# A change to a kernel

A Trainium2 kernel in Tile. Each change is traced through the code before it is run; then its result is given, and at the end why.

## The inputs

From the reference program:

~~~python
D_MODEL = 2048
BATCH = 1
SEQ = 1024
DEPTH = 2
D_MIX = D_MODEL
EPS = 1e-6
SWA_HEAD_DIM = 64
SWA_HEADS = D_MIX // 2 // SWA_HEAD_DIM
SWA_KV_HEADS = 4
SWA_GROUP = SWA_HEADS // SWA_KV_HEADS
SWA_WIDTH = SWA_HEADS * SWA_HEAD_DIM
SWA_KV_WIDTH = SWA_KV_HEADS * SWA_HEAD_DIM
WINDOW = 128
ROT_DIM = SWA_HEAD_DIM // 4
ROPE_THETA = 500000.0
SG_WIDTH = D_MIX // 4
SG_GROUPS = 8
SG_GROUP_DIM = SG_WIDTH // SG_GROUPS
SG_CHUNK = 128
GLA_HEADS = 4
GLA_WIDTH = D_MIX // 4
GLA_DV = GLA_WIDTH // GLA_HEADS
GLA_DK = GLA_DV // 2
GLA_KEY_WIDTH = GLA_HEADS * GLA_DK
GLA_GATE_RANK = 16
GLA_GATE_TAU = 16.0
GLA_CHUNK = 64
IN_SIZES = (SWA_WIDTH, SWA_KV_WIDTH, SWA_KV_WIDTH,
            SG_WIDTH, SG_WIDTH,
            GLA_KEY_WIDTH, GLA_KEY_WIDTH, GLA_WIDTH,
            GLA_GATE_RANK,
            D_MIX)
IN_PROJ_WIDTH = SWA_WIDTH + 2 * SWA_KV_WIDTH + 2 * SG_WIDTH + 2 * GLA_KEY_WIDTH + GLA_WIDTH + GLA_GATE_RANK + D_MIX
_drawn_inputs = setup_inputs
def setup_inputs(seed: int = 0) -> dict:
    key = jax.random.key(seed)
    ks = jax.random.split(key, 17)
    nrm = jax.random.normal
    f32 = jnp.float32
    x = nrm(ks[0], (BATCH, SEQ, D_MODEL), f32)
    c = nrm(ks[1], (BATCH, D_MODEL), f32)
    positions = jax.random.randint(ks[2], (BATCH, 1), 0, 4096, dtype=jnp.int32) + jnp.arange(SEQ, dtype=jnp.int32)[None, :]
    w_mod = nrm(ks[3], (DEPTH, D_MODEL, 3 * D_MODEL), f32) * (0.5 * D_MODEL ** -0.5)
    b_mod = 0.01 * nrm(ks[4], (DEPTH, 3 * D_MODEL), f32)
    g_pre = 1.0 + 0.05 * nrm(ks[5], (DEPTH, D_MODEL), f32)
    g_post = 1.0 + 0.05 * nrm(ks[6], (DEPTH, D_MODEL), f32)
    w_in = nrm(ks[7], (DEPTH, D_MODEL, IN_PROJ_WIDTH), f32) * (D_MODEL ** -0.5)
    w_out = nrm(ks[8], (DEPTH, D_MIX, D_MODEL), f32) * (D_MIX ** -0.5)
    swa_sinks = 0.5 * nrm(ks[9], (DEPTH, SWA_HEADS), f32)
    sg_w = nrm(ks[10], (DEPTH, SG_GROUPS, SG_CHUNK, SG_CHUNK), f32) * (SG_CHUNK ** -0.5)
    sg_b = 1.0 + 0.1 * nrm(ks[11], (DEPTH, SG_GROUPS, SG_CHUNK), f32)
    sg_ln_g = 1.0 + 0.05 * nrm(ks[12], (DEPTH, SG_WIDTH), f32)
    sg_ln_b = 0.02 * nrm(ks[13], (DEPTH, SG_WIDTH), f32)
    gla_w_gate_up = nrm(ks[14], (DEPTH, GLA_GATE_RANK, GLA_KEY_WIDTH), f32) * (GLA_GATE_RANK ** -0.5)
    gla_b_gate = 0.1 * nrm(ks[15], (DEPTH, GLA_KEY_WIDTH), f32)
    gla_norm_g = 1.0 + 0.05 * nrm(ks[16], (DEPTH, GLA_DV), f32)
    return {'x': x, 'c': c, 'positions': positions, 'w_mod': w_mod, 'b_mod': b_mod,
            'g_pre': g_pre, 'g_post': g_post, 'w_in': w_in, 'w_out': w_out, 'swa_sinks': swa_sinks,
            'sg_w': sg_w, 'sg_b': sg_b, 'sg_ln_g': sg_ln_g, 'sg_ln_b': sg_ln_b,
            'gla_w_gate_up': gla_w_gate_up, 'gla_b_gate': gla_b_gate, 'gla_norm_g': gla_norm_g}
def setup_inputs(seed=0):
    import zlib
    import numpy as np
    out = dict(_drawn_inputs(seed))
    spreads = {}
    factors = {'b_mod': 3.028,
     'g_post': 2.672,
     'swa_sinks': 8.0,
     'sg_b': 2.753,
     'sg_ln_g': 7.894,
     'sg_ln_b': 33.546,
     'gla_b_gate': 3.668,
     'gla_norm_g': 3.72}
    for name, (base, spread) in spreads.items():
        noise = np.random.default_rng([zlib.crc32(name.encode()), seed]).standard_normal(out[name].shape)
        drawn = base * np.exp(spread * noise) if base else spread * noise
        out[name] = __import__('jax').numpy.asarray(drawn.astype(out[name].dtype))
    for name, factor in factors.items():
        out[name] = (out[name] * factor).astype(out[name].dtype)
    return out
~~~

## The kernel

This version passes the check below. Parts that the changes do not touch are left out, as marked.

~~~python
from collections import deque
from contextlib import ExitStack
import concourse.bass as bass
import concourse.tile as tile
from concourse import mybir
from concourse.masks import make_identity
from concourse._compat import with_exitstack
F32 = mybir.dt.float32
F32R = mybir.dt.float32r
BF16 = mybir.dt.bfloat16
I32 = mybir.dt.int32
U8 = mybir.dt.uint8
AF = mybir.ActivationFunctionType
ALU = mybir.AluOpType
AX = mybir.AxisListType
PSUM = bass.MemoryType.PSUM
DRAM = bass.MemoryType.DRAM
P = 128
D = 2048
SEQ = 1024
DEPTH = 2
NH = 2
H = SEQ // NH
NT = H // P
NK = D // P
KC = 2
EPS = 1e-6
GROUPS = ("kcq", "q0", "cv", "q1", "zc", "sv", "su", "zb", "za0", "za1")
LAG = {"s": (3, 4), "e": 14, "t": (3, 5)}
GELU_C = 0.7978845608028654
CAP = -640.0
PRIO = 300
WM0 = 9
@with_exitstack
def hybrid_kernel(ctx: ExitStack, tc: tile.TileContext, a, y_out):
    nc = tc.nc
    const = ctx.enter_context(tc.tile_pool(name="const", bufs=1))
    dram = ctx.enter_context(tc.tile_pool(name="dram", bufs=1, space=DRAM))
    act_p = ctx.enter_context(tc.tile_pool(name="act", bufs=16))
    wraw_p = ctx.enter_context(tc.tile_pool(name="wraw", bufs=2))
    whl_p = ctx.enter_context(tc.tile_pool(name="whl", bufs=3))
    t2_p = ctx.enter_context(tc.tile_pool(name="t2", bufs=4))
    sm = ctx.enter_context(tc.tile_pool(name="sm", bufs=2))
    pj = ctx.enter_context(tc.tile_pool(name="pj", bufs=6, space=PSUM))
    mx = ctx.enter_context(tc.tile_pool(name="mx", bufs=2, space=PSUM))
    pools = {}
    V, S, G, PE = nc.vector, nc.scalar, nc.gpsimd, nc.tensor
    def load(out, in_):
        nc.sync.dma_start(out=out, in_=in_)
    def urgent():
        return tc.high_priority(offset=PRIO)
    clock = [0]
    lanes = {}
    def start(name, gen):
        lanes.setdefault(name, [deque(), None, 0])[0].append(gen)
    def step(lane):
        if lane[1] is None:
            if not lane[0]:
                return False
            lane[1] = lane[0].popleft()
        try:
            lane[2] = clock[0] + next(lane[1])
        except StopIteration:
            lane[1] = None
            lane[2] = clock[0]
        return True
    def tick():
        clock[0] += 1
        for lane in lanes.values():
            while (lane[1] is not None or lane[0]) and lane[2] <= clock[0]:
                step(lane)
    def drain(name, until=lambda: False):
        lane = lanes.get(name)
        while lane is not None and not until() and step(lane):
            pass
    def hold(shape=(P, 512), dt=F32):
        return pools["hold"].tile(list(shape), dt, tag="hold", name="hold")
    def t2(shape=(P, 512), dt=F32):
        return t2_p.tile(list(shape), dt, tag="t2", name="t2")
    def junk_tile():
        return sm.tile([P, 512], BF16, tag="junk", name="junk", bufs=1)
    def io_tile():
        return pools["q"].tile([P, 512], F32, tag="q", name="q")
    def mxt():
        return mx.tile([P, 512], F32, tag="mx", name="mx")
    def pjt():
        return pj.tile([P, 512], F32, tag="pj", name="pj")
    def col(n, name):
        return sm.tile([P, n], F32, tag=name, name=name)
    ident = const.tile([P, P], F32, name="ident")
    make_identity(nc, ident)
    ones = const.tile([P, P], F32, name="ones")
    V.memset(ones, 1.0)
    amask = const.tile([P, 2, P], F32, name="amask")
    pmask = const.tile([P, P], U8, name="pmask")
    gmask = const.tile([P, 3, P], U8, name="gmask")
    fcol = const.tile([P, 2], F32, name="fcol")
    load(fcol, a["k_fcol"])
    def rsqrt(out, src, n):
        i = sm.tile([P, n], I32, tag="rq_i", name="rq_i")
        V.tensor_scalar(i, src.bitcast(I32), 1, None, ALU.logical_shift_right)
        V.tensor_scalar(i, i, -1.0, 1597463007.0, ALU.mult, ALU.add)
        yv = i.bitcast(F32)
        for it in range(3):
            w = sm.tile([P, n], F32, tag="rq_w", name="rq_w")
            V.tensor_tensor(w, yv, yv, ALU.mult)
            V.scalar_tensor_tensor(w, w, -0.5, src, ALU.mult, ALU.mult)
            dst = out if it == 2 else sm.tile([P, n], F32, tag="rq_y", name="rq_y")
            V.scalar_tensor_tensor(dst, w, 1.5, yv, ALU.add, ALU.mult)
            yv = dst
    craw = const.tile([P, NK], F32, name="craw")
    load(craw, a["c"])
    sc = const.tile([P, NK], F32, name="sc")
    S.activation(sc, craw, AF.Tanh, scale=0.5)
    V.scalar_tensor_tensor(sc, sc, 1.0, craw, ALU.add, ALU.mult)
    V.tensor_scalar(sc, sc, 0.5, None, ALU.mult)
    cs_d = [[dram.tile([P, H], F32, name=f"cs{h}_{k}") for k in range(2)] for h in range(NH)]
    def rope_tables(h):
        two_pi = 6.283185307179586
        c1 = 6.28125
        c2 = 0.00193500518798828125
        c3 = two_pi - c1 - c2
        magic = 12582912.0
        ang = t2((P, H))
        pi_ = ang.bitcast(I32)
        load(pi_, a["positions"][0:1, h * H:(h + 1) * H].broadcast_to([P, H]))
        V.tensor_copy(ang, pi_)
        V.tensor_scalar(ang, ang, fcol[:, 0:1], None, ALU.mult)
        yield 2
        for k in range(2):
            n = t2((P, H))
            V.tensor_scalar(n, ang, 1.0 / two_pi, 0.25 if k == 0 else 0.0, ALU.mult, ALU.add)
            V.tensor_scalar(n, n, magic, None, ALU.add)
            V.tensor_scalar(n, n, magic, None, ALU.subtract)
            yield 2
            r = t2((P, H))
            V.scalar_tensor_tensor(r, n, -c1, ang, ALU.mult, ALU.add)
            V.scalar_tensor_tensor(r, n, -c2, r, ALU.mult, ALU.add)
            V.scalar_tensor_tensor(r, n, -c3, r, ALU.mult, ALU.add)
            yield 2
            if k == 0:
                V.tensor_scalar(r, r, two_pi / 4, None, ALU.add)
            V.tensor_scalar(r, r, 3.1415925, -3.1415925, ALU.min, ALU.max)
            if k == 1:
                V.tensor_scalar(r, r, fcol[:, 1:2], None, ALU.mult)
            yield 3
            S.activation(r, r, AF.Sin)
            load(cs_d[h][k], r)
            yield 3
    acol = [const.tile([P, NK], F32, name=f"acol{l}") for l in range(DEPTH)]
    bcol = [const.tile([P, NK], F32, name=f"bcol{l}") for l in range(DEPTH)]
    mb = [const.tile([P, 2, NK], F32, name=f"mb{l}") for l in range(DEPTH)]
    gpc = [const.tile([P, NK], F32, name=f"gpc{l}") for l in range(DEPTH)]
    gate_d = [[dram.tile([P, 512], F32, name=f"gate{l}_{n}") for n in range(4)] for l in range(DEPTH)]
    def mod_columns(l, c, acc, partials):
        tp = mxt()
        if partials == P:
            for s in range(4):
                PE.matmul(tp[:, s:s + 1], lhsT=acc[:, s * P:(s + 1) * P], rhs=ones[:, 0:1], start=True, stop=True)
            m = tp[:, 0:4]
        else:
            for s in range(4):
                PE.transpose(tp[:, s * P:(s + 1) * P], acc[:, s * P:(s + 1) * P], ident)
            m = col(4, "mod_m")
            V.tensor_reduce(m, tp.rearrange("p (s r i) -> p s r i", s=4, i=32)[:, :, :, 0], AX.X, ALU.add)
        m = m.rearrange("p (k s) -> p k s", k=2)
        j = slice(2 * c, 2 * c + 2)
        V.tensor_tensor(bcol[l][:, j], m[:, :, 0], mb[l][:, 0, j], ALU.add)
        t = col(2, "mod_t")
        V.tensor_tensor(t, m[:, :, 1], mb[l][:, 1, j], ALU.add)
        V.scalar_tensor_tensor(acol[l][:, j], t, 1.0, gpc[l][:, j], ALU.add, ALU.mult)
    done = set()
    def mod_chunk(l, c):
        acc = pools["ma"].tile([P, 512], F32, tag="ma", name="ma")
        ws = []
        def fetch(k):
            w = pools["wm"].tile([P, 512], F32, tag="wm", name="wm")
            load(w, a["w_mod"][l, c, :, k])
            ws.append(w)
# ... lines 180 to 191 left out
        else:
# ... lines 193 to 200 left out
            V.tensor_tensor(acc, acc, gp, ALU.mult)
            load(gate_d[l][n], acc)
        done.add((l, c))
        yield 2
    rstd = {}
    xsrc = {}
    x1_d = [[dram.tile([4, P, NT, P], F32, name=f"x1_{h}_{n}") for n in range(4)] for h in range(NH)]
    def x_tile(l, h, j):
        return a["x"][h, j] if l == 0 else x1_d[h][j // 4][j % 4]
    def x_row(l, h, n, t):
        src = a["x"][h, 4 * n:4 * n + 4] if l == 0 else x1_d[h][n]
        return src[:, :, t].rearrange("j p c -> p j c")
    def x_stats(h, tile_of):
        ss = sm.tile([P, NT, NK], F32, tag="xss", name="xss", bufs=1)
        for j in range(NK):
            xt = tile_of()
            load(xt, x_tile(0, h, j))
            for t in range(NT):
                junk = junk_tile()
                S.activation(junk[:, 0:P], xt[:, t], AF.Square, accum_out=ss[:, t, j:j + 1])
            yield 4
        finish_stats(0, h, ss)
    def finish_stats(l, h, ss):
        tot = col(NT, "xtot")
        V.tensor_reduce(tot, ss, AX.X, ALU.add)
        V.tensor_scalar(tot, tot, 1.0 / D, EPS, ALU.mult, ALU.add)
        r = const.tile([P, NT], F32, name=f"rstd{l}_{h}")
        rsqrt(r, tot, NT)
        rstd[l, h] = r
    def split(v):
        s = act_p.tile([P, 2, 512], F32R, tag="act", name="act")
        S.copy(s[:, 0], v)
        V.tensor_tensor(s[:, 1], v, s[:, 0].bitcast(F32), ALU.subtract)
        return s
    def h_scale(l, h, xt, eng=V):
        eng.tensor_tensor(xt, xt, rstd[l, h].unsqueeze(2).broadcast_to([P, NT, P]), ALU.mult)
    def h_fill(l, h, j, xt):
        pt = mxt()
        for t in range(NT):
            PE.transpose(pt[:, t * P:(t + 1) * P], xt[:, t], ident)
        v = t2()
        V.tensor_scalar(v, pt, acol[l][:, j:j + 1], bcol[l][:, j:j + 1], ALU.mult, ALU.add)
        return split(v)
    def h_filler_x(h, slots):
        xs = []
        def fetch():
            if len(xs) < NK:
                xt = io_tile()
                load(xt, a["x_f"][len(xs)])
                xs.append(xt)
        for _ in range(3):
            fetch()
        r = hold()
        with urgent():
            diag = t2((P, NT, P))
            for t in range(NT):
                V.tensor_scalar(diag[:, t], ident, rstd[0, h][:, t:t + 1], None, ALU.mult)
            ps = mxt()
            PE.matmul(ps, lhsT=ones, rhs=diag.rearrange("p t c -> p (t c)"), start=True, stop=True)
            S.copy(r, ps)
        def on_k(k):
            with urgent():
                fetch()
                xt = xs[k]
                V.scalar_tensor_tensor(xt, xt, acol[0][:, k:k + 1], r, ALU.mult, ALU.mult)
                b = bcol[0][:, k:k + 1]
                s = act_p.tile([P, 2, 512], F32R, tag="act", name="act")
                S.activation(s[:, 0], xt, AF.Identity, bias=b)
                V.scalar_tensor_tensor(s[:, 1], xt, b, s[:, 0].bitcast(F32), ALU.add, ALU.subtract)
                slots.append(s)
        return on_k
    def h_filler(l, h, slots):
        xs = []
        def fetch():
            if len(xs) < NK:
                xt = io_tile().rearrange("p (t c) -> p t c", t=NT)
                load(xt, x_tile(l, h, len(xs)))
                xs.append(xt)
        for _ in range(3):
            fetch()
        h_scale(l, h, xs[0])
        def on_k(k):
            with urgent():
                fetch()
                if k + 1 < NK:
                    h_scale(l, h, xs[k + 1])
                slots.append(h_fill(l, h, k, xs[k]))
        return on_k
    wsrc = []
# ... lines 290 to 293 left out
    def w_load():
        if wat[0] < len(wsrc):
            src, cols = wsrc[wat[0]]
            wat[0] += 1
            if deep and wat[0] % 2:
                raw = pools["pt"].tile([P, KC, cols], F32, tag="PT", name="wraw2")
            else:
                raw = wraw_p.tile([P, KC, cols], F32, tag="wraw", name="wraw")
            load(raw, src)
            raws.append(raw)
    def w_split():
        if raws:
            raw = raws.popleft()
            hl = whl_p.tile([P, 2] + list(raw.shape[1:]), F32R, tag="whl", name="whl")
            S.copy(hl[:, 0], raw)
            V.tensor_tensor(hl[:, 1], raw, hl[:, 0].bitcast(F32), ALU.subtract)
            ready.append(hl)
            w_load()
    def w_take():
        with urgent():
            w_split()
        return ready.popleft()
    def mm_f(ps, hl, k2, m, slot, k):
        c = slice(m * P, (m + 1) * P)
        whi, wlo = hl[:, 0, k2, c], hl[:, 1, k2, c]
        PE.matmul(ps, lhsT=whi, rhs=slot[:, 0], start=(k == 0), stop=False)
        PE.matmul(ps, lhsT=whi, rhs=slot[:, 1], start=False, stop=False)
        PE.matmul(ps, lhsT=wlo, rhs=slot[:, 0], start=False, stop=(k == NK - 1))
    def mm_t(ps, hl, k2, t, slot, k):
        c = slice(t * P, (t + 1) * P)
        whi, wlo = hl[:, 0, k2], hl[:, 1, k2]
        PE.matmul(ps, lhsT=slot[:, 0, c], rhs=whi, start=(k == 0), stop=False)
        PE.matmul(ps, lhsT=slot[:, 0, c], rhs=wlo, start=False, stop=False)
        PE.matmul(ps, lhsT=slot[:, 1, c], rhs=whi, start=False, stop=(k == NK - 1))
    def group(mm, which, cols, slots, on_k=None):
        ps = [pjt()[:, 0:cols] for _ in which]
        for kc in range(NK // KC):
            hl = w_take()
            for k2 in range(KC):
                k = kc * KC + k2
                for m, w in enumerate(which):
                    mm(ps[m], hl, k2, w, slots[k], k)
                    tick()
                if on_k is not None:
                    on_k(k)
        return ps
    def proj_f(cols, slots, on_k=None):
        return group(mm_f, range(cols // P), 512, slots, on_k)
    def proj_t(cols, slots, on_k=None, toks=range(NT)):
        return group(mm_t, toks, cols, slots, on_k)
    swap = [i + 8 if i < 8 else i - 8 if i < 16 else i for i in range(32)]
    def att():
        return pools["at"].tile([P, 512], F32, tag="at", name="at")
    def rope(dst, raw, cst):
        sh = att()
        V.stream_shuffle(sh, raw, swap)
        V.tensor_tensor(dst, raw, cst[0], ALU.mult)
        V.tensor_tensor(sh, sh, cst[1], ALU.mult)
        V.tensor_tensor(dst, dst, sh, ALU.add)
    def silu2(dst, ps):
        t = t2()
        S.activation(t, ps, AF.Tanh, scale=0.5)
        V.scalar_tensor_tensor(dst, t, 1.0, ps, ALU.add, ALU.mult)
    def gelu2(dst, ps):
        x = t2()
        u = t2()
        with urgent():
            S.copy(x, ps)
        S.activation(u, x, AF.Square)
        V.tensor_scalar(u, u, 0.044715, 1.0, ALU.mult, ALU.add)
        V.tensor_tensor(u, u, x, ALU.mult)
        S.activation(u, u, AF.Tanh, scale=GELU_C)
        V.scalar_tensor_tensor(dst, u, 1.0, x, ALU.add, ALU.mult)
    y_d = [[dram.tile([P, 512], F32, name=f"y{h}_{j}") for j in range(NK)] for h in range(NH)]
    state = {}
    turn = [0]
    states = [const.tile([P, 2, 2, P], F32, name=f"gstate{k}") for k in range(2)]
# ... lines 371 to 374 left out
    wup_t = const.tile([64, 256], F32, name="wup_t")
# ... lines 376 to 388 left out
    def att_split(q):
        qs = pools["qs"].tile([P, 2, H], F32R, tag="qs", name="qs")
        for p in range(2):
            r, o = slice(64 * p, 64 * p + 64), slice(64 - 64 * p, 128 - 64 * p)
            S.copy(qs[r, p], q[r])
            V.tensor_tensor(qs[o, p], q[r], qs[r, p].bitcast(F32), ALU.subtract)
        return qs
    def attention(l, h, g0, qt, vt, cst):
        rope(qt[0], qt[0], cst)
        yield 5
        qs = att_split(qt[0])
        yield 6
        for m in range(4):
            i = 4 * g0 + m
            j = i // 4
            M = pools["m"].tile([P, 2, NT, P], F32, tag="M", name="M")
# ... lines 405 to 452 left out
            for p in range(2):
# ... lines 454 to 456 left out
                pt = pools["pt"].tile([P, 2, NT, P], F32, tag="PT", name="PT")
# ... lines 458 to 474 left out
    def tok_to_y(h, ytok, base):
        for c in range(4):
            tp = mxt()
            for n in range(NT):
                PE.transpose(tp[:, n * P:(n + 1) * P], ytok[n][:, c * P:(c + 1) * P], ident)
            yt = att()
            S.copy(yt, tp)
            load(y_d[h][base + c], yt)
            yield 3
# ... lines 484 to 509 left out
    def gla_scores(l, h, i, cq, ck, b):
# ... lines 511 to 528 left out
        def put(p, ps, m, parts):
            pv = ps.rearrange("p (n t) -> p n t", t=P)
            for e, c in parts:
                V.copy_predicated(sts[p][e, :, c], gmask[e, m, c].unsqueeze(1).broadcast_to(list(sts[p][e, :, c].shape)),
                                  pv[e, :, c])
        rows = [slice(64 * p, 64 * p + 64) for p in range(2)]
        quads = [slice(e, e + 32) for e in range(0, P, 32)]
        def near(lhs, rhs, m):
            ps = [mxt() for _ in range(2)]
            for n in range(NT):
                for e in quads:
                    o = slice(n * P + e.start, n * P + e.stop)
                    for p, r in enumerate(rows):
                        PE.matmul(ps[p][e, o], lhsT=lhs[r, o], rhs=rhs[r, o], start=True, stop=True)
            for p in range(2):
                put(p, ps[p], m, [(e, e) for e in quads])
        xs = []
# ... lines 546 to 550 left out
        ps = [mxt() for _ in range(2)]
        def far(x, hs, n):
            for e in range(0, P, 2 * hs):
                o = n * P + e
                for p, r in enumerate(rows):
                    PE.matmul(ps[p][e:e + hs, o + hs:o + 2 * hs], lhsT=x[r, o:o + hs], rhs=x[r, o + hs:o + 2 * hs],
                              start=True, stop=True)
# ... lines 558 to 578 left out
        S.activation(kk, dq, AF.Exp, scale=-1.0 / 16)
        S.activation(dq, dq, AF.Exp, scale=1.0 / 16)
# ... lines 581 to 586 left out
        S.activation(qd, b, AF.Exp, scale=1.0 / 16)
        el = sm.tile([P, NT], F32, tag=f"el{i}", name=f"el{i}")
# ... lines 589 to 593 left out
        S.activation(kd, kd, AF.Exp, scale=-1.0 / 16)
# ... lines 595 to 602 left out
    def gla_blocks(l, h, res, cv):
        outs = []
        halves = (slice(0, 64), slice(64, P))
        for n in range(NT):
# ... lines 607 to 630 left out
            if not last:
                st = states[turn[0] % 2]
                turn[0] += 1
                for i in range(2):
                    for p, t in enumerate(halves):
                        if first:
                            V.tensor_copy(st[t, p, i], sp[t, i * P:(i + 1) * P])
                        else:
                            V.scalar_tensor_tensor(st[t, p, i], state[l][t, p, i], res[i][2][t, n:n + 1],
                                                   sp[t, i * P:(i + 1) * P], ALU.mult, ALU.add)
                state[l] = st
            yield 7
        ss = sm.tile([P, NT, 4], F32, tag="gss", name="gss")
        for n in range(NT):
            for hd in range(4):
                junk = junk_tile()
                S.activation(junk[:, 0:P], outs[n][:, hd], AF.Square, accum_out=ss[:, n, hd:hd + 1])
        ssf = ss.rearrange("p n h -> p (n h)")
        V.tensor_scalar(ssf, ssf, 1.0 / P, EPS, ALU.mult, ALU.add)
        rs = sm.tile([P, NT, 4], F32, tag="grs", name="grs")
        rsqrt(rs.rearrange("p n h -> p (n h)"), ssf, 16)
        for n in range(NT):
            V.tensor_tensor(outs[n], outs[n], rs[:, n].unsqueeze(2).broadcast_to([P, 4, P]), ALU.mult)
            yield 1
        return outs
    def in_phase(l, h, slots, pre=None):
        cst = []
        for k in range(2):
            t = pools["cs"].tile([P, H], F32, tag=f"cs{k}", name=f"cs{k}")
            load(t, cs_d[h][k])
            cst.append(t)
        def evac(n, tile_of, ps, scale=1.0):
            out = []
            with tc.high_priority(offset=600):
                for m in range(n):
                    t = tile_of()
                    if scale == 1.0:
                        S.copy(t, ps[m])
                    else:
                        S.activation(t, ps[m], AF.Copy, scale=scale)
                    out.append(t)
            return out
        def keys(kraw):
            for j in range(2):
                rope(kraw[j], kraw[j], cst)
                yield 5
                split_keys(j, kraw[j], h == 0)
                yield 5
        ps = pre or proj_f(512, slots)
        kraw = evac(2, t2, ps)
        cq = evac(2, hold, ps[2:], 0.125)
        start("att", keys(kraw))
        ps = ps[4:] + proj_f(P, slots) if pre else proj_f(256, slots)
        ck = evac(2, hold, ps)
        ps = proj_t(272, slots)
        vt = evac(4, lambda: pools["v"].tile([P, 272], F32, tag="v", name="v"), ps)
        vt = [vprev.get(l)] + vt
        vprev[l] = vt[-1]
        res = []
        outs = []
        def gla_a():
            b = yield from gates(l, [t[:, 256:272] for t in vt[1:]])
            for i in range(2):
                res.append((yield from gla_scores(l, h, i, cq[i], ck[i], b[i])))
        def gla_b(cv):
            outs.extend((yield from gla_blocks(l, h, res, cv)))
        start("gla", gla_a())
        qt = evac(4, io_tile, proj_f(512, slots))
        start("att", attention(l, h, 0, qt, vt, cst))
        cv = evac(4, hold, proj_t(512, slots))
        start("gla", gla_b(cv))
        ps = proj_f(512, slots)
        drain("att", until=lambda: lanes["att"][1] is None)
        qt = evac(4, io_tile, ps)
        start("att", attention(l, h, 1, qt, vt, cst))
        ps = proj_t(512, slots)
        zt = []
        for n in range(NT):
            t = hold()
            with urgent():
                silu2(t, ps[n])
            zt.append(t)
        def gla_c():
            gn = t2()
            load(gn.rearrange("p (h d) -> p h d", h=4), a["gla_norm_g"][l:l + 1].unsqueeze(1).broadcast_to([P, 4, P]))
            for n in range(NT):
                V.scalar_tensor_tensor(zt[n], zt[n], 0.5, gn, ALU.mult, ALU.mult)
                of = outs[n].rearrange("p h d -> p (h d)")
                V.tensor_tensor(of, of, zt[n], ALU.mult)
                yield 2
            yield from tok_to_y(h, [o.rearrange("p h d -> p (h d)") for o in outs], 12)
        start("gla", gla_c())
        ps = proj_t(512, slots)
        vn = []
        for n in range(NT):
            vn.append(hold())
            gelu2(vn[n], ps[n])
        def norm():
            mv = sm.tile([P, NT, 2], F32, tag="ln_mv", name="ln_mv")
            for n in range(NT):
                st = col(6, "ln_st")
                V.bn_stats(st, vn[n])
                V.bn_aggr(mv[:, n], st)
# ... lines 734 to 748 left out
        ps = proj_f(512, slots)
# ... lines 750 to 754 left out
        ps = proj_f(512, slots)
# ... lines 756 to 786 left out
        def za(ps, g):
            out = []
            with urgent():
                for m in range(4):
                    s = hold()
                    silu2(s, ps[m])
                    yt = io_tile()
                    load(yt, y_d[h][4 * g + m])
                    V.tensor_tensor(s, s, yt, ALU.mult)
                    out.append(s)
            return out
        ps = proj_f(512, slots)
# ... lines 799 to 803 left out
        def fetch():
            if len(yts) < 8:
                yt = io_tile()
                load(yt, y_d[h][8 + len(yts)])
                yts.append(yt)
        def on_k(k):
            with urgent():
                if k >= 1:
                    fetch()
                if k < 4:
                    ys.append(split(s0[k]))
                elif k < 12:
                    ys.append(split(yts[k - 4]))
        ps = proj_f(512, slots, on_k)
# ... lines 818 to 821 left out
    def out_phase(l, h, ys, fill, cuts=(tuple(range(NT)),)):
        og = {}
        xr = {}
        ss = sm.tile([P, NT, 4], F32, tag="oss", name="oss")
        def finals(toks):
# ... lines 827 to 830 left out
            ro = col(nt, "ro")
            rsqrt(ro, tot, nt)
            sx = sm.tile([P, NT, 4], F32, tag="xss4", name="xss4")
            todo = [(t, n) for n in range(4) for t in toks]
            def fetch(t, n):
                if (t, n) not in xr:
                    xr[t, n] = t2()
                    load(xr[t, n].rearrange("p (j c) -> p j c", j=4), x_row(l, h, n, t))
            for i, (t, n) in enumerate(todo):
                for nxt in todo[i:i + 2]:
                    fetch(*nxt)
                o = og[t, n]
                m = toks.index(t)
                V.scalar_tensor_tensor(o, o, ro[:, m:m + 1], xr[t, n], ALU.mult, ALU.add)
                if l == DEPTH - 1:
                    r0 = h * H + t * P
                    load(y_out[0, r0:r0 + P, n * 512:(n + 1) * 512], o)
                else:
                    S.activation(junk_tile(), o, AF.Square, accum_out=sx[:, t, n:n + 1])
                    load(x_row(l + 1, h, n, t), o.rearrange("p (j c) -> p j c", j=4))
                yield 3
            if l < DEPTH - 1:
                finish_stats(l + 1, h, sx)
        for n in range(4):
            gt = pools["gp"].tile([P, 512], F32, tag="gp", name="gp")
            drain("mod", until=lambda: (l, 8 + n) in done)
            load(gt, gate_d[l][n])
            for toks in cuts if n == 3 else (tuple(range(NT)),):
                if n == 3 and len(cuts) > 1 and toks == cuts[-1]:
                    spare = [io_tile() for _ in range(4)] + [k[:, 0:512].bitcast(F32) for k in kh]
                    for n2 in range(4):
                        for t in toks:
                            xr[t, n2] = spare.pop(0)
                            load(xr[t, n2].rearrange("p (j c) -> p j c", j=4), x_row(l, h, n2, t))
                ps = proj_t(512, ys, fill() if n == 3 and fill else None, toks)
                with urgent():
                    for m, t in enumerate(toks):
                        S.activation(junk_tile(), ps[m], AF.Square, accum_out=ss[:, t, n:n + 1])
                        o = hold()
                        V.tensor_tensor(o, ps[m], gt, ALU.mult)
                        og[t, n] = o
                if n == 3:
                    start("fin", finals(toks))
    phases = [(l, h) for l in range(DEPTH) for h in range(NH)]
    for l, h in phases:
        G_ = [(a["w_in"][l, k], 512) for k in range(len(GROUPS))]
        seq = [G_[0], (a["w_ck"][l], 256), (a["w_vcg"][l], 272)] + G_[1:]
        if (l, h) == (0, 0):
            seq = [(a["w_ck"][l, :, :, P:], P)] + seq[2:]
        cuts = [[(src[:, k:k + KC], c) for k in range(0, NK, KC)] for src, c in seq]
        outs_ = [[(a["w_out"][l, n][:, k:k + KC], 512) for k in range(0, NK, KC)] for n in range(4)]
        cuts += outs_ + (outs_[3:] if (l, h) == phases[-1] else [])
        for c in cuts:
            wsrc.extend(c)
    slots = []
    with tc.tile_pool(name="start", bufs=1) as st:
        scb = st.tile([P, NK, 32], F32, name="scb")
        V.tensor_copy(scb, sc.unsqueeze(2).broadcast_to([P, NK, 32]))
        xg = [st.tile([P, 4, NT, P], F32, name=f"x0_{g}") for g in range(4)]
        ss0 = sm.tile([P, NT, 4], F32, tag="xss4", name="xss4")
        load(mb[0], a["b_mod_col"][0])
        load(gpc[0], a["g_pre"][0])
        ws = deque()
        raw_a, raw_b, hl_a, hl_b = deque(), deque(), deque(), deque()
        def first_load(c):
            if c < 8:
                k = slice(c * KC, (c + 1) * KC)
                pool, tag = (st, "raw_a") if c % 3 == 2 else (wraw_p, "wraw")
                r = pool.tile([P, KC, 512], F32, tag=tag, name="raw_a")
                load(r, a["w_in"][0, 0, :, k])
                raw_a.append(r)
                r = st.tile([P, KC, P], F32, name="raw_b", bufs=3)
                load(r, a["w_ck"][0, :, k, 0:P])
                raw_b.append(r)
        def first_split(c):
            if c < 8:
                for raw, hls, cols in ((raw_a, hl_a, 512), (raw_b, hl_b, P)):
                    r = raw.popleft()
                    if cols == P:
                        hl = st.tile([P, 2, KC, P], F32R, name="hl_b", bufs=2)
                    else:
                        hl = whl_p.tile([P, 2, KC, 512], F32R, tag="whl", name="whl")
                    S.copy(hl[:, 0], r)
                    V.tensor_tensor(hl[:, 1], r, hl[:, 0].bitcast(F32), ALU.subtract)
                    hls.append(hl)
        def mod_load(i):
            if i < 64:
                w = st.tile([P, 2, 512], F32, name="wm0", bufs=WM0)
                load(w, a["w_mod"][0, i // 8, :, 2 * (i % 8):2 * (i % 8) + 2])
                ws.append(w)
        for i in range(WM0 - 1):
            mod_load(i)
        for g in range(4):
            load(xg[g], a["x"][0, 4 * g:4 * g + 4].rearrange("j p t c -> p j t c"))
        for _ in rope_tables(0):
            pass
        first_load(0)
        for g in range(4):
            for t in range(NT):
                S.activation(junk_tile().rearrange("p (j c) -> p j c", j=4), xg[g][:, :, t], AF.Square,
                             accum_out=ss0[:, t, g:g + 1])
        finish_stats(0, 0, ss0)
        psk = [pjt() for _ in range(5)]
        mps = pjt()
        def work():
            for c in range(8):
                if c < 7:
                    first_split(c + 1)
                    first_load(c + 3)
                else:
                    w_split()
                    w_split()
                if c in (5, 6):
                    w_load()
                hls = [hl_a.popleft(), hl_b.popleft()]
                for k2 in range(KC):
                    k = c * KC + k2
                    for m in range(5):
                        mm_f(psk[m], hls[m // 4], k2, m % 4, slots[k], k)
                        yield
        def tail(c, acc):
            mod_columns(0, c, acc, 4)
            yield
            for j in (2 * c, 2 * c + 1):
                pt = mxt()
                for t in range(NT):
                    PE.transpose(pt[:, t * P:(t + 1) * P], xg[j // 4][:, j % 4, t], ident)
                v = t2()
                V.tensor_scalar(v, pt, acol[0][:, j:j + 1], bcol[0][:, j:j + 1], ALU.mult, ALU.add)
                slots.append(split(v))
                yield
        todo = work()
        rest = iter(())
        at = [0]
        def go(n=1):
            for _ in range(n):
                if at[0] // 5 < min(len(slots), NK):
                    at[0] += 1
                    next(todo)
        first_split(0)
        for c in range(8):
            for q in range(8):
                mod_load(8 * c + q + WM0 - 1)
                w = ws.popleft()
                for kk in range(2):
                    k = 2 * q + kk
                    r = 32 * (k % 4)
                    PE.matmul(mps[r:r + 32, :], lhsT=scb[:, k], rhs=w[:, kk], start=(k < 4), stop=(k >= 12))
                if q in (2, 3):
                    h_scale(0, 0, xg[c // 2][:, 2 * (c % 2) + q - 2], G)
                if c == 0 and q in (2, 5):
                    first_load(1 + q // 4)
                if q >= 1:
                    next(rest, None)
                go()
            acc = st.tile([P, 512], F32, name="mod_acc", bufs=2)
            with urgent():
                S.copy(acc, mps)
            go(2)
            rest = tail(c, acc)
            if c in (0, 7):
                for _ in rest:
                    pass
        for _ in todo:
            pass
    load(mb[1], a["b_mod_col"][1])
    load(gpc[1], a["g_pre"][1])
    load(amask, a["k_amask"])
    pm32 = t2((P, P), I32)
    load(pm32, a["k_pmask"])
    V.tensor_copy(pmask, pm32)
    gm32 = t2((P, 3, P), I32)
    load(gm32, a["k_gmask"])
    V.tensor_copy(gmask, gm32)
    for l in range(DEPTH):
        s_ = const.tile([P, 16], F32, name=f"nsink{l}")
        load(s_, a["swa_sinks"][l:l + 1].broadcast_to([P, 16]))
        V.tensor_scalar(s_, s_, -1.0, None, ALU.mult)
        nsink.append(s_)
        b_ = const.tile([P, 2], F32, name=f"bgate{l}")
# ... lines 1011 to 1015 left out
    for name, bufs in (("hold", 16), ("gp", 1), ("cs", 1), ("v", 6), ("q", 4), ("qs", 1), ("m", 1), ("pt", 2), ("wm", 2), ("at", 2),
                       ("ma", 1), ("kk", 1)):
        pools[name] = ctx.enter_context(tc.tile_pool(name=name, bufs=bufs))
    kh = [pools["kk"].tile([P, P + H], F32R, name=f"kh{g}") for g in range(4)]
    kl = [pools["kk"].tile([P, P + H], F32R, name=f"kl{j}") for j in range(2)]
    start("mod", iter((60,)))
    for n in range(4):
        start("mod", mod_chunk(0, 8 + n))
    start("mod", rope_tables(1))
    start("mod", x_stats(1, lambda: pools["wm"].tile([P, NT, P], F32, tag="wm", name="wm")))
    for c in range(12):
        start("mod", mod_chunk(1, c))
    pre = psk
    for k, (l, h) in enumerate(phases):
        ys = in_phase(l, h, slots, pre)
        pre = None
        slots = []
        def fill(k=k, slots=slots):
            l2, h2 = phases[k + 1]
            if l2 != l:
                drain("mod")
            drain("mod", until=lambda: (l2, h2) in rstd)
            drain("fin")
            return h_filler(l2, h2, slots) if l2 else h_filler_x(h2, slots)
        if k + 1 < len(phases):
            out_phase(l, h, ys, fill)
        else:
            deep.append(True)
            w_load()
            w_load()
            out_phase(l, h, ys, None, ((0, 1), (2, 3)))
    drain("fin")
_INS = ["x", "x_f", "c", "positions", "w_mod", "b_mod", "b_mod_col", "g_pre", "g_post", "w_in", "w_vcg", "w_ck",
        "w_out", "swa_sinks", "sg_w", "sg_b", "sg_ln_g", "sg_ln_b", "gla_w_gate_up", "gla_b_gate", "gla_norm_g",
        "k_amask", "k_pmask", "k_gmask", "k_fcol"]
def layout(i):
    import numpy as np
    L = DEPTH
# ... lines 1054 to 1058 left out
    w = i["w_in"]
    def ktiles(cols):
        m = w[:, :, cols]
        return m.reshape(L, 16, P, -1).transpose(0, 2, 1, 3)
    r = np.arange
    cols = {
        "kcq": np.concatenate([r(1024, 1280), r(2560, 2816)]),
        "q0": qc[:512], "q1": qc[512:],
        "sv": r(2048, 2560), "su": r(1536, 2048), "zb": r(4624, 5136),
        "cv": r(3072, 3584), "zc": r(5136, 5648),
        "za0": 3600 + qc[:512], "za1": 3600 + qc[512:],
    }
    o = {}
    o["w_in"] = np.stack([ktiles(cols[g]) for g in GROUPS], axis=1)
    o["w_vcg"] = ktiles(np.concatenate([r(1280, 1536), r(3584, 3600)]))
    o["w_ck"] = ktiles(r(2816, 3072))
    rows = np.concatenate([qc[:512], r(1024, 2048), qc[512:]])
    o["w_out"] = i["w_out"][:, rows].reshape(L, 16, P, 4, 512).transpose(0, 3, 2, 1, 4)
    o["x"] = i["x"].reshape(NH, NT, P, 16, P).transpose(0, 3, 2, 1, 4)
    o["x_f"] = i["x"][0, H:].T.reshape(16, P, H)
    o["c"] = i["c"].reshape(16, P).T
    o["positions"] = i["positions"]
    wm = i["w_mod"].reshape(L, 16, P, 3 * D)
    shift, scale, gate = (wm[..., k * D:(k + 1) * D] for k in range(3))
    ss = np.stack([shift.reshape(L, 16, P, 8, 2, P), scale.reshape(L, 16, P, 8, 2, P)], axis=5)
    chunks = np.concatenate([ss.reshape(L, 16, P, 8, 512), gate.reshape(L, 16, P, 4, 512)], axis=3)
    o["w_mod"] = chunks.transpose(0, 3, 2, 1, 4)
    o["b_mod"] = i["b_mod"]
    o["b_mod_col"] = i["b_mod"].reshape(L, 3, 16, P)[:, 0:2].transpose(0, 3, 1, 2)
    o["g_pre"] = i["g_pre"].reshape(L, 16, P).transpose(0, 2, 1)
    o["g_post"] = i["g_post"]
    o["swa_sinks"] = i["swa_sinks"][:, heads]
    o["sg_w"] = i["sg_w"].transpose(0, 3, 1, 2)
    o["sg_b"] = i["sg_b"].reshape(L, 4, 2, P).transpose(0, 2, 1, 3)
    o["sg_ln_g"] = i["sg_ln_g"]
    o["sg_ln_b"] = i["sg_ln_b"]
    o["gla_w_gate_up"] = i["gla_w_gate_up"]
    o["gla_b_gate"] = i["gla_b_gate"].reshape(L, 2, P).transpose(0, 2, 1)
    o["gla_norm_g"] = i["gla_norm_g"]
    k, q = np.meshgrid(r(P), r(P), indexing="ij")
    o["k_amask"] = np.stack([k <= q, k > q], axis=1).astype(np.float32)
    o["k_pmask"] = (q <= k).astype(np.int32)
    def lev(hs):
        return (k // (2 * hs) == q // (2 * hs)) & (k % (2 * hs) < hs) & (q % (2 * hs) >= hs)
# ... lines 1103 to 1109 left out
def kernel(**inputs):
# ... lines 1111 to 1118 left out
    for name in _INS:
        a = _np.ascontiguousarray(laid[name])
        arrays[f"in_{name}_dram"] = a
        args[name] = nc.dram_tensor(f"in_{name}_dram", a.shape, _mybir.dt.from_np(a.dtype), kind="ExternalInput").ap()
    out = nc.dram_tensor("out_0_dram", (1, SEQ, D), _mybir.dt.float32, kind="ExternalOutput").ap()
# ... lines 1124 to 1128 left out
~~~

## The check

Each version is built for the chip and then run in the instruction-level simulator with its race detector on. The run must end, and the outputs must be finite and agree with the reference within bounds. A version can fail by a data race, a semaphore race, a deadlock, NaN or inf, wrong values, a read of memory that it has not written, or a refusal by the build. The simulator fills memory that was never written with NaN and refuses most reads of bytes that still belong to an earlier tile. Tile gives a tile its slot at its first write; tiles of one tag take their slots in the order in which the code first writes them, while other ready work may be reordered; a deadlock over slots is found when the kernel is built.

## Change 1, to the kernel above

~~~diff
--- before.py
+++ after.py
@@ -30,7 +30,7 @@
 GELU_C = 0.7978845608028654
 CAP = -640.0
 PRIO = 300
-WM0 = 9
+WM0 = 12
 @with_exitstack
 def hybrid_kernel(ctx: ExitStack, tc: tile.TileContext, a, y_out):
     nc = tc.nc
@@ -96,16 +96,16 @@
     gmask = const.tile([P, 3, P], U8, name="gmask")
     fcol = const.tile([P, 2], F32, name="fcol")
     load(fcol, a["k_fcol"])
-    def rsqrt(out, src, n):
-        i = sm.tile([P, n], I32, tag="rq_i", name="rq_i")
+    def rsqrt(out, src, n, pool=sm):
+        i = pool.tile([P, n], I32, tag="rq_i", name="rq_i")
         V.tensor_scalar(i, src.bitcast(I32), 1, None, ALU.logical_shift_right)
         V.tensor_scalar(i, i, -1.0, 1597463007.0, ALU.mult, ALU.add)
         yv = i.bitcast(F32)
         for it in range(3):
-            w = sm.tile([P, n], F32, tag="rq_w", name="rq_w")
+            w = pool.tile([P, n], F32, tag="rq_w", name="rq_w")
             V.tensor_tensor(w, yv, yv, ALU.mult)
             V.scalar_tensor_tensor(w, w, -0.5, src, ALU.mult, ALU.mult)
-            dst = out if it == 2 else sm.tile([P, n], F32, tag="rq_y", name="rq_y")
+            dst = out if it == 2 else yv
             V.scalar_tensor_tensor(dst, w, 1.5, yv, ALU.add, ALU.mult)
             yv = dst
     craw = const.tile([P, NK], F32, name="craw")
@@ -246,7 +246,7 @@
         def fetch():
             if len(xs) < NK:
                 xt = io_tile()
-                load(xt, a["x_f"][len(xs)])
+                load(xt, a["x_f"][1, len(xs)])
                 xs.append(xt)
         for _ in range(3):
             fetch()
@@ -680,8 +680,7 @@
         kraw = evac(2, t2, ps)
         cq = evac(2, hold, ps[2:], 0.125)
         start("att", keys(kraw))
-        ps = ps[4:] + proj_f(P, slots) if pre else proj_f(256, slots)
-        ck = evac(2, hold, ps)
+        ck = evac(2, hold, ps[4:] if pre else proj_f(256, slots))
         ps = proj_t(272, slots)
         vt = evac(4, lambda: pools["v"].tile([P, 272], F32, tag="v", name="v"), ps)
         vt = [vprev.get(l)] + vt
@@ -876,7 +875,7 @@
         G_ = [(a["w_in"][l, k], 512) for k in range(len(GROUPS))]
         seq = [G_[0], (a["w_ck"][l], 256), (a["w_vcg"][l], 272)] + G_[1:]
         if (l, h) == (0, 0):
-            seq = [(a["w_ck"][l, :, :, P:], P)] + seq[2:]
+            seq = seq[2:]
         cuts = [[(src[:, k:k + KC], c) for k in range(0, NK, KC)] for src, c in seq]
         outs_ = [[(a["w_out"][l, n][:, k:k + KC], 512) for k in range(0, NK, KC)] for n in range(4)]
         cuts += outs_ + (outs_[3:] if (l, h) == phases[-1] else [])
@@ -884,113 +883,115 @@
             wsrc.extend(c)
     slots = []
     with tc.tile_pool(name="start", bufs=1) as st:
+        load(mb[0], a["b_mod_col"][0])
+        load(gpc[0], a["g_pre"][0])
+        xq = [act_p.tile([P, 2, H], F32, tag="act", name="xq") for _ in range(8)]
+        for c in range(8):
+            load(xq[c], a["x_f"][0, 2 * c:2 * c + 2].rearrange("j p t -> p j t"))
         scb = st.tile([P, NK, 32], F32, name="scb")
         V.tensor_copy(scb, sc.unsqueeze(2).broadcast_to([P, NK, 32]))
-        xg = [st.tile([P, 4, NT, P], F32, name=f"x0_{g}") for g in range(4)]
-        ss0 = sm.tile([P, NT, 4], F32, tag="xss4", name="xss4")
-        load(mb[0], a["b_mod_col"][0])
-        load(gpc[0], a["g_pre"][0])
         ws = deque()
         raw_a, raw_b, hl_a, hl_b = deque(), deque(), deque(), deque()
         def first_load(c):
             if c < 8:
                 k = slice(c * KC, (c + 1) * KC)
-                pool, tag = (st, "raw_a") if c % 3 == 2 else (wraw_p, "wraw")
-                r = pool.tile([P, KC, 512], F32, tag=tag, name="raw_a")
+                r = wraw_p.tile([P, KC, 512], F32, tag="wraw", name="raw_a")
                 load(r, a["w_in"][0, 0, :, k])
                 raw_a.append(r)
-                r = st.tile([P, KC, P], F32, name="raw_b", bufs=3)
-                load(r, a["w_ck"][0, :, k, 0:P])
+                r = st.tile([P, KC, 256], F32, name="raw_b", bufs=2)
+                load(r, a["w_ck"][0, :, k])
                 raw_b.append(r)
         def first_split(c):
             if c < 8:
-                for raw, hls, cols in ((raw_a, hl_a, 512), (raw_b, hl_b, P)):
+                for raw, hls, cols in ((raw_a, hl_a, 512), (raw_b, hl_b, 256)):
                     r = raw.popleft()
-                    if cols == P:
-                        hl = st.tile([P, 2, KC, P], F32R, name="hl_b", bufs=2)
+                    if cols == 256:
+                        hl = st.tile([P, 2, KC, cols], F32R, name="hl_b", bufs=2)
                     else:
-                        hl = whl_p.tile([P, 2, KC, 512], F32R, tag="whl", name="whl")
+                        hl = whl_p.tile([P, 2, KC, cols], F32R, tag="whl", name="whl")
                     S.copy(hl[:, 0], r)
                     V.tensor_tensor(hl[:, 1], r, hl[:, 0].bitcast(F32), ALU.subtract)
                     hls.append(hl)
-        def mod_load(i):
-            if i < 64:
-                w = st.tile([P, 2, 512], F32, name="wm0", bufs=WM0)
-                load(w, a["w_mod"][0, i // 8, :, 2 * (i % 8):2 * (i % 8) + 2])
-                ws.append(w)
-        for i in range(WM0 - 1):
-            mod_load(i)
-        for g in range(4):
-            load(xg[g], a["x"][0, 4 * g:4 * g + 4].rearrange("j p t c -> p j t c"))
-        for _ in rope_tables(0):
-            pass
+        def mod_load(c, qs=range(8)):
+            if c < 8:
+                for q in qs:
+                    w = st.tile([P, 2, 512], F32, name="wm0", bufs=WM0)
+                    load(w, a["w_mod"][0, c, :, 2 * q:2 * q + 2])
+                    ws.append(w)
+        mod_load(0)
         first_load(0)
-        for g in range(4):
-            for t in range(NT):
-                S.activation(junk_tile().rearrange("p (j c) -> p j c", j=4), xg[g][:, :, t], AF.Square,
-                             accum_out=ss0[:, t, g:g + 1])
-        finish_stats(0, 0, ss0)
-        psk = [pjt() for _ in range(5)]
-        mps = pjt()
+        mod_load(1, range(4))
+        sums = mxt()
+        for c in range(8):
+            sq = st.tile([P, 2, H], F32, name="sq", bufs=2)
+            S.activation(sq, xq[c], AF.Square)
+            s2 = st.tile([P, H], F32, name="s2", bufs=2)
+            V.tensor_tensor(s2, sq[:, 0], sq[:, 1], ALU.add)
+            PE.matmul(sums, lhsT=ones, rhs=s2, start=(c == 0), stop=(c == 7))
+        r0 = st.tile([P, H], F32, name="r0")
+        V.tensor_scalar(r0, sums, 1.0 / D, EPS, ALU.mult, ALU.add)
+        rsqrt(r0, r0, H, st)
+        psk = [pjt() for _ in range(6)]
         def work():
             for c in range(8):
                 if c < 7:
                     first_split(c + 1)
-                    first_load(c + 3)
+                    first_load(c + 2)
                 else:
                     w_split()
                     w_split()
-                if c in (5, 6):
+                if c in (6, 7):
                     w_load()
                 hls = [hl_a.popleft(), hl_b.popleft()]
                 for k2 in range(KC):
                     k = c * KC + k2
-                    for m in range(5):
+                    for m in range(6):
                         mm_f(psk[m], hls[m // 4], k2, m % 4, slots[k], k)
                         yield
-        def tail(c, acc):
-            mod_columns(0, c, acc, 4)
-            yield
-            for j in (2 * c, 2 * c + 1):
-                pt = mxt()
-                for t in range(NT):
-                    PE.transpose(pt[:, t * P:(t + 1) * P], xg[j // 4][:, j % 4, t], ident)
-                v = t2()
-                V.tensor_scalar(v, pt, acol[0][:, j:j + 1], bcol[0][:, j:j + 1], ALU.mult, ALU.add)
-                slots.append(split(v))
-                yield
-        todo = work()
-        rest = iter(())
-        at = [0]
-        def go(n=1):
-            for _ in range(n):
-                if at[0] // 5 < min(len(slots), NK):
-                    at[0] += 1
-                    next(todo)
-        first_split(0)
-        for c in range(8):
-            for q in range(8):
-                mod_load(8 * c + q + WM0 - 1)
+        def mod_products(mps, part):
+            for q in range(4 * part, 4 * part + 4):
                 w = ws.popleft()
                 for kk in range(2):
                     k = 2 * q + kk
                     r = 32 * (k % 4)
                     PE.matmul(mps[r:r + 32, :], lhsT=scb[:, k], rhs=w[:, kk], start=(k < 4), stop=(k >= 12))
-                if q in (2, 3):
-                    h_scale(0, 0, xg[c // 2][:, 2 * (c % 2) + q - 2], G)
-                if c == 0 and q in (2, 5):
-                    first_load(1 + q // 4)
-                if q >= 1:
-                    next(rest, None)
-                go()
+        def columns(c, mps):
             acc = st.tile([P, 512], F32, name="mod_acc", bufs=2)
+            S.copy(acc, mps)
+            mod_columns(0, c, acc, 4)
+        def fill(c):
+            for j in range(2):
+                k = 2 * c + j
+                xt, b = xq[c][:, j], bcol[0][:, k:k + 1]
+                V.scalar_tensor_tensor(xt, xt, acol[0][:, k:k + 1], r0, ALU.mult, ALU.mult)
+                s = act_p.tile([P, 2, 512], F32R, tag="act", name="act")
+                S.activation(s[:, 0], xt, AF.Identity, bias=b)
+                V.scalar_tensor_tensor(s[:, 1], xt, b, s[:, 0].bitcast(F32), ALU.add, ALU.subtract)
+                slots.append(s)
+        todo = work()
+        def go(n):
+            for _ in range(n):
+                next(todo)
+        first_split(0)
+        for c in range(8):
+            mps = mxt()
+            mod_products(mps, 0)
+            if c:
+                go(5)
+            mod_load(c + 1, range(4, 8))
+            if c == 0:
+                first_load(1)
+            mod_products(mps, 1)
+            mod_load(c + 2, range(4))
             with urgent():
-                S.copy(acc, mps)
-            go(2)
-            rest = tail(c, acc)
-            if c in (0, 7):
-                for _ in rest:
+                columns(c, mps)
+                fill(c)
+            if c:
+                go(7)
+            if c == 1:
+                for _ in rope_tables(0):
                     pass
+        go(12)
         for _ in todo:
             pass
     load(mb[1], a["b_mod_col"][1])
@@ -1075,7 +1076,7 @@
     rows = np.concatenate([qc[:512], r(1024, 2048), qc[512:]])
     o["w_out"] = i["w_out"][:, rows].reshape(L, 16, P, 4, 512).transpose(0, 3, 2, 1, 4)
     o["x"] = i["x"].reshape(NH, NT, P, 16, P).transpose(0, 3, 2, 1, 4)
-    o["x_f"] = i["x"][0, H:].T.reshape(16, P, H)
+    o["x_f"] = i["x"][0].T.reshape(16, P, NH, H).transpose(2, 0, 1, 3)
     o["c"] = i["c"].reshape(16, P).T
     o["positions"] = i["positions"]
     wm = i["w_mod"].reshape(L, 16, P, 3 * D)
~~~

### Trace

1. The diff, hunk by hunk.
- `WM0` goes from 9 to 12 (slots of tag `wm0`, pool `start`).
- `rsqrt` takes a pool, and `rq_y` is replaced by an in-place write of `yv`.
- `h_filler_x` reads `a["x_f"][1, k]`. In `layout`, `x_f` becomes [NH, 16, P, H].
- `in_phase` takes `ck` from `ps[4:]` when `pre` is given. `seq` for (0, 0) drops the `w_ck` piece.
- The start block loses `xg`, `ss0`, `finish_stats(0, 0)`, the x transposes and the GpSimd `h_scale` calls. It gains eight `xq` tiles in `act_p` under tag `act`, plus `sq`, `s2` and `r0` in `st`, and `sums` and `mps` in `mx`. `psk` grows from 5 to 6, `raw_b` and `hl_b` widen to 256 columns, and the order of `work`, `mod_load`, `columns` and `fill` is new.

2. Layout and shapes. `i["x"][0].T` is [2048, 1024]. The reshape to (16, P, 2, 512) and the transpose (2, 0, 1, 3) give [2, 16, 128, 512]. `a["x_f"][0, 2c:2c+2]` rearranged to "p j t" is [128, 2, 512], which matches `xq[c]`. Index [1, k] is the second half of the sequence, as the former `x[0, H:]` was. The feature order 128·j+p is unchanged. The shapes agree.

3. Does the in-place `rsqrt` damage its operands? `rsqrt(r0, r0, H, st)` reads `src` in `V.scalar_tensor_tensor(w, w, -0.5, src, ...)` on each of three passes, and only the third writes `out`, after that read. `dst = yv` is an elementwise write over its own input at the same addresses. Tile orders the instructions, and the values hold.

4. The sum of squares. `ones` is [128, 128] and `s2` is [128, 512], so each matmul puts the column sums on all 128 partitions. Eight matmuls, start at c=0 and stop at c=7, cover 16 feature tiles. `sums` is 512 fp32, one bank. `r0` then holds 1/rms per token, which is what `fill` multiplies over the free axis. No other matmul enters that bank meanwhile.

5. PSUM. `psk` takes all six `pj` banks. In `mx` (2 banks), `sums` is slot 0 and is released after `V.tensor_scalar(r0, sums, ...)`. `mps` for c=0 is slot 1. The `tp` of `mod_columns` takes slot 0, and `mps` for c=1 takes the slot that `S.copy(acc, mps)` freed. At most two are live. `mps` is written per 32-row quadrant with `start=(k < 4)`, so each quadrant is started once.

6. Is `ws` taken in the right order within 12 slots? Before the loop, c0 q0-7 and c1 q0-3 make 12. At c=0, four are popped, c1 q4-7 are loaded, four more are popped, and c2 q0-3 are loaded. Pops at c=1 are c1 q0-3, then q4-7. At c=6, `mod_load(7, 4-7)` is the last real load and `mod_load(8, ...)` does nothing. At c=7 the last eight are popped. Slots and order fit.

7. `work` yields 8·2·6 = 96 times. Trips c=1..7 advance 12 each, 84 in all, and `go(12)` makes 96. At trip c, `go` consumes `slots[2(c-1)]` and `slots[2(c-1)+1]`, already appended by `fill(c-1)`. At work c=6, `w_load` puts one raw. At c=7 the first `w_split` pops it and reloads, the second does the same, and `w_load` leaves two raws. `ready` holds two tiles, and with `hl_a` for c=7 that makes three `whl` slots. This count closes.

8. Weights. `psk[4]` and `psk[5]` use `hls[1]` with m%4 = 0 and 1, the two 128-column halves of `w_ck`. `ps[4:]` has two banks, so `ck` gets two tiles. `seq[2:]` begins with `w_vcg`, and the next projection is `proj_t(272)`. The source list agrees.

9. Space in `st`, per partition. New: 12·4096 + 2048 (`scb`) + 4096 (`raw_b`) + 8192 (`hl_b`) + 8192 (`sq`) + 4096 (`s2`) + 2048 (`r0`) + 4096 (`rq_i`, `rq_w`) + 4096 (`mod_acc`) = 86016. Old: 36864 + 2048 + 32768 + 4096 + 3072 + 4096 + 4096 = 87040. It shrinks by 1 KiB.

10. Tag `act`: `act_p` still has `bufs=16`. Do eight `xq` tiles plus sixteen `s` tiles fit through it in order? The first writes are `xq[0..7]` by the loads, taking slots 0-7. Then `fill(c)` makes two `s` tiles per trip.
- c=0: s0 and s1 take slots 8 and 9. `xq[0]` is last read by the second `V.scalar_tensor_tensor(s[:, 1], xt, b, ...)` and is freed there.
- c=3: s6 and s7 take slots 14 and 15. `xq[0..3]` are free afterwards.
- c=4: s8 and s9 take the slots of `xq[0]` and `xq[1]`.
- c=5: s10 and s11 take those of `xq[2]` and `xq[3]`.
- c=6: s12 and s13 take those of `xq[4]` and `xq[5]`.
- c=7, j=0: s14 takes that of `xq[6]`. Live now are s0..s14, fifteen tiles, and `xq[7]`, one tile. All sixteen slots are held.
- c=7, j=1: s15 needs a seventeenth slot.

11. Can one of those sixteen be released before s15's first write? `xq[7]` is still read through `xt = xq[7][:, 1]` by `S.activation(s[:, 0], xt, AF.Identity, bias=b)`, which is itself the first write of s15, and then by the `V.scalar_tensor_tensor` into `s[:, 1]`. Its release therefore waits on the instruction that waits for the slot.

12. Can s0..s14 free one? `slots` goes to `in_phase(0, 0, slots, pre)`, where `proj_t(272, slots)` and every later `group` reads `slots[k]` for k=0..15. Matmuls of k=0 recur in each group, and the last group starts only after earlier groups have read `slots[15]`, which is s15. In `work` too, `psk` needs `slots[15]` to end its accumulation before it is evacuated and the `pj` banks can be reused. Thus s0 cannot be released until s15 has been written. Reordering other ready work does not help, since the reads of s0 by later groups depend on s15 through those banks. The cycle is closed on both sides.

13. Does the omitted code matter? The omitted parts of `in_phase` and `norm` could only add readers. The printed `proj_f(512, slots)` calls already hold the tiles.

14. Weighing. Layout, accumulation, `ws`, `whl`, `mx` and space all close. The `act` tag needs 17 live tiles in 16 slots at c=7, j=1, on every schedule, because tiles of one tag are first written in code order. The forecast is a slot deadlock, found as the kernel is built, before any value is computed.

Verdict before the run: it deadlocks (chance of passing: 3 in 100).

### Result

The version deadlocked.

~~~text
DeadlockException: Deadlock detected!
Tile pj_1173 (needed by I-1182, InstMatmult from kernel.py::325) is waiting for a slot of tag 'pj' (without tag= or offset=, a tile's tag is its name) of pool 'pj' (bufs=6); all of that tag's slots are held by pj_273, pj_274, pj_275, pj_276, pj_277, pj_278.
Tile wraw_1180 (needed by I-1181, InstDMACopy from kernel.py::49) is waiting for a slot of tag 'wraw' (without tag= or offset=, a tile's tag is its name) of pool 'wraw' (bufs=2); all of that tag's slots are held by wraw_1053, wraw_1055.
Tile act_1021 (needed by I-1022, InstActivation from kernel.py::968) is waiting for a slot of tag 'act' (without tag= or offset=, a tile's tag is its name) of pool 'act' (bufs=16); all of that tag's slots are held by act_1017, act_336, act_340, act_415, act_419, act_543, act_547, act_643, act_647, act_743, act_747, act_843, act_847, act_935, act_939, xq_176.
Tile whl_1177 (needed by I-1178, InstTensorCopy from kernel.py::308) is waiting for a slot of tag 'whl' (without tag= or offset=, a tile's tag is its name) of pool 'whl' (bufs=3); all of that tag's slots are held by whl_1045, whl_1050, whl_972.
If the tiles on a line above must be live at the same time, raise bufs= for their tag or give some of them another tag.
  line 1125, in kernel: with _tile.TileContext(nc) as tc:
~~~

## Trying a fix

Steps 10 and 11 found this fault: `act_1021` is s15, its sixteen holders are s0..s14 and `xq_176`, which is `xq[7]`. A repair must end the last read of `xq[7]` before s15 is written; putting the scaled copy in `t2` costs no space.

~~~diff
--- before.py
+++ after.py
@@ -963,6 +963,6 @@
             for j in range(2):
                 k = 2 * c + j
-                xt, b = xq[c][:, j], bcol[0][:, k:k + 1]
-                V.scalar_tensor_tensor(xt, xt, acol[0][:, k:k + 1], r0, ALU.mult, ALU.mult)
+                xt, b = t2(), bcol[0][:, k:k + 1]
+                V.scalar_tensor_tensor(xt, xq[c][:, j], acol[0][:, k:k + 1], r0, ALU.mult, ALU.mult)
                 s = act_p.tile([P, 2, 512], F32R, tag="act", name="act")
                 S.activation(s[:, 0], xt, AF.Identity, bias=b)
~~~

The multiply for j=1 is now the last reader of `xq[7]` and depends on no slot of s15, so sixteen `act` slots suffice. The new risk is tag `t2`: each copy ends with its split, and `rope_tables(0)` holds few of the four slots at once. The `pj`, `whl` and `wraw` lines should clear, since they wait behind s15. A fault hidden in values or left-out lines remains possible, but the printed counts close. Chance of passing: 88 in 100.

The patched version passed the check.

The run confirms that the sixteen `act` slots now suffice and that `t2`, with its four slots, carries the scaled copies; the patched version was not run on a chip. The patch cures the fault for the check and adds no order beyond the slots' own. It gives up the scaling in place in `xq`, so the copies now share `t2` with `rope_tables(0)`. The try says that a repair "must end the last read of `xq[7]` before s15 is written"; that is too strict, since a seventeenth `act` slot or a tag of its own for `xq` would also break this cycle, where the space allows it. The printed code shows no second place to mend.

## Why change 1 failed

A tile takes its slot at its first write, as the check's description says, and keeps it until the last instruction that uses it. A tile must therefore not be read by the instruction that first writes the tile waiting for its slot. Before the change x lay in `xg`, in pool `st`, and in the start block tag `act` held only the sixteen tiles of `split`. `h_filler_x` has the same three operations, but there `xt` is an `io_tile()` in pool `q`.

On a chip. The build stops while the instructions are being ordered, so no program exists and nothing reaches a chip.

The trace in hindsight. The forecast was right, and steps 10 to 12 decided it. The recounts agree: 86016 against 87040 bytes, 96 yields, 12 `wm0` slots, three `whl` tiles. Step 13 speaks of left-out lines ("could only add readers"), but the cycle needs none of them. The patched version keeps everything else, and its pass settles the doubts of steps 2 to 9 for the check: layout, in-place `rsqrt`, the banks of `mx`, the order of `ws`, the weight list and the space.

To carry over. When temporary tiles share a tag with tiles that all stay live, count the tiles that are live at each allocation, the last one included. Where a new tile finds no free slot, some holder's last use must not depend on the new tile's first write; otherwise the tag needs one more slot or the temporaries need another tag.
